# A hybrid block: two FFNs around gated recurrence and pooling branches

A Trainium2 kernel in Tile, and a series of changes to it. Each change is traced through the code, then its result is given.

The kernel runs one feed-forward network, a mixer with a gated recurrence (`hgrn`) and a pooling branch, and a second feed-forward network with a final norm. Large products use seven block products (`pair`, for two weights, and `tok`), each operand split into a high and a low F32R part and multiplied three ways by `mm3`. Tiles come from the tags "a", "w", "q", "u" and "h" with the slot counts of `ROOM`, and PSUM banks from those of `BANKS`. In the mixer, `among` runs the 12 steps of a head and, after each step, a share of the parts (the False yields) of the pairs beside it, under a manual schedule that keeps TensorE in code order. A `pair` without `third` leaves its last two products in `waiting`, and the next `flushed()`, mostly the next pair's, runs them.

## The inputs

The reference program's inputs, by name, type and shape:

~~~text
x: float32 [1, 1024, 1024]
p: float32 [1, 1, 1024, 256]
ffn1_norm: float32 [1, 1024]
ffn1_w1: float32 [1, 1024, 2816]
ffn1_w3: float32 [1, 1024, 2816]
ffn1_w2: float32 [1, 2816, 1024]
mix_norm: float32 [1, 1024]
w_in: float32 [1, 1024, 6656]
hgrn_lb: float32 [2, 1024]
hgrn_onorm: float32 [1, 1024]
w_branch_a: float32 [1, 1024, 1024]
pool_w: float32 [1, 4, 128, 128]
pool_scale: float32 [1, 512]
w_branch_b: float32 [1, 512, 1024]
w_out: float32 [1, 1024, 1024]
ffn2_norm: float32 [1, 1024]
ffn2_w1: float32 [1, 1024, 2816]
ffn2_w3: float32 [1, 1024, 2816]
ffn2_w2: float32 [1, 2816, 1024]
ple_norm: float32 [1, 1024]
ple_w_gate: float32 [1, 1024, 1024]
ple_w_proj: float32 [1, 256, 1024]
ple_post_norm: float32 [1, 1024]
final_norm: float32 [1024]
~~~

## The kernel

This version passes the check below. Parts that the changes do not touch are left out, as marked.

~~~python
from contextlib import ExitStack
import concourse.bass as bass
import concourse.tile as tile
from concourse import mybir
from concourse._compat import with_exitstack
from concourse.masks import make_identity
F32 = mybir.dt.float32
F32R = mybir.dt.float32r
BF16 = mybir.dt.bfloat16
U32 = mybir.dt.uint32
U16 = mybir.dt.uint16
AF = mybir.ActivationFunctionType
ALU = mybir.AluOpType
P = 128
T = 1024
D = 1024
NT = T // P
KC = D // P
FC = 22
FP = FC // 2
HEADS = 8
NG = 4
HALF = 512
EPS = 1e-6
LEVELS = (1, 2, 4, 8, 16, 32, 64)
WARM = 34
ROOM = {"a": (1024, 28), "w": (1024, 12), "q": (1024, 4), "u": (512, 8), "h": (512, 5)}
BANKS = {"pA": 3, "pB": 1, "pC": 1, "aux": 3}
L, R = slice(0, HALF), slice(HALF, 2 * HALF)
@with_exitstack
def hybrid_block(ctx: ExitStack, tc: tile.TileContext, a: dict, out: bass.AP):
    nc = tc.nc
    const = ctx.enter_context(tc.tile_pool(name="const", bufs=1))
    sb = ctx.enter_context(tc.tile_pool(name="sb", bufs=1))
    psum = ctx.enter_context(tc.tile_pool(name="psum", bufs=1, space=bass.MemoryType.PSUM))
    dram = ctx.enter_context(tc.tile_pool(name="dram", bufs=1, space=bass.MemoryType.DRAM))
    n_names = [0]
    def name(s):
        n_names[0] += 1
        return f"{s}_{n_names[0]}"
    def t_(tag, s, dt=F32):
        n, bufs = ROOM[tag]
        return sb.tile([P, n], dt, tag=tag, name=name(s), bufs=bufs)
    def bank(tag, s=None):
        return psum.tile([P, HALF], F32, tag=tag, name=name(s or tag), bufs=BANKS[tag])
    def small(s, shape, dt=F32):
        return const.tile(list(shape), dt, tag=s, name=s, bufs=1)
    def in_dram(s, n=HALF):
        return dram.tile([P, n], F32, name=name(s))
    def add(o, x, y):
        nc.vector.tensor_tensor(o, x, y, ALU.add)
    def sub(o, x, y):
        nc.vector.tensor_tensor(o, x, y, ALU.subtract)
    def mul(o, x, y):
        nc.vector.tensor_tensor(o, x, y, ALU.mult)
    def pool_add(o, x, y):
        nc.gpsimd.tensor_tensor(o, x, y, ALU.add)
    def pool_sub(o, x, y):
        nc.gpsimd.tensor_tensor(o, x, y, ALU.subtract)
# ... lines 60 to 75 left out
    for t in range(16):
        nc.gpsimd.memset(invc[:, t : t + 1], 1.0 / (t + 1))
    def split(src, hi, lo):
        nc.scalar.copy(hi, src)
        nc.vector.tensor_tensor(lo, src, hi.bitcast(F32), ALU.subtract)
    def hilo(src, tag, s):
        n = src.shape[1]
        hi, lo = t_(tag, s + "h", F32R)[:, :n], t_(tag, s + "l", F32R)[:, :n]
        split(src, hi, lo)
        return hi, lo
    def hilo_half(src, tag, s):
        t = t_(tag, s, F32R)
        n = src.shape[1]
        hi, lo = t[:, :n], t[:, HALF : HALF + n]
        split(src, hi, lo)
        return hi, lo
    def halves(hl, m=HALF):
        n = hl[1].shape[1] // m
        return [(hl[0][:, c], hl[1][:, c]) for c in (slice(i * m, (i + 1) * m) for i in range(n))]
    behind, latest = [None], [None]
    def load(dst, src, at_once=False):
        with ExitStack() as turn:
            if behind[0] is not None and not at_once:
                turn.enter_context(tc.issue_after(behind[0]))
            latest[0] = nc.sync.dma_start(out=dst, in_=src).ins
        return dst
    def store(dst, src):
        latest[0] = nc.sync.dma_start(out=dst, in_=src).ins
    def mm3(ps, ah, al, bh, bl, first, last):
        kw = {"skip_group_check": True}
        nc.tensor.matmul(ps, ah, bh, start=first, stop=False, **kw)
        nc.tensor.matmul(ps, ah, bl, start=False, stop=False, **kw)
        nc.tensor.matmul(ps, al, bh, start=False, stop=last, **kw)
    def chunks(t, n=4):
        return [t[:, c * P : (c + 1) * P] for c in range(n)]
    stat_n = [0]
    def rstd(rs, ss, n):
        nc.vector.tensor_scalar(rs, ss, 1.0 / n, EPS, ALU.mult, ALU.add)
        nc.gpsimd.tensor_tensor(rs, rs, mhalf[:, : rs.shape[1]], ALU.pow)
    def stat(s, n=1):
        return const.tile([P, n], F32, tag=f"{s}{n}", name=name(s), bufs=4)
    def gain_rows(ap, tag="w"):
        return load(t_(tag, "gain"), ap.partition_broadcast(P))
# ... lines 119 to 123 left out
    NAMES = ("B11", "B21", "B22", "T1", "T2", "T3", "N4")
    def act_first(act, b11, b21):
        tile_ = t_("a", "x0h", F32R), t_("a", "x0l", F32R)
        for c, b in ((L, b11), (R, b21)):
            split(b, tile_[0][:, c], tile_[1][:, c])
        one, two = halves(tile_)
        act["B11"].append(one)
        act["B21"].append(two)
    def act_second(act, b11, b21, p12, b22, g, ng):
        t1, t3 = t_("w", "t1"), t_("w", "t3")
        nc.vector.scalar_tensor_tensor(t1[:, L], p12, g, b11, ALU.mult, ALU.subtract)
        nc.vector.scalar_tensor_tensor(t3[:, L], p12, ng, b22, ALU.mult, ALU.add)
        sub(t1[:, R], b22, t1[:, L])
        sub(t3[:, R], b21, t1[:, R])
        for t, names in ((t1, ("T1", "T2")), (t3, ("T3", "N4"))):
            for n_, hl in zip(names, halves(hilo(t, "a", "x" + names[0]))):
                act[n_].append(hl)
    def new_act():
        return {n_: [] for n_ in NAMES}
    def normed_rows(x, ts):
        res = []
        for t in ts:
            xn = t_("a", "xn")
            ss, rs = stat("ss"), stat("rs")
            nc.scalar.activation(xn, x[t], AF.Square, accum_out=ss)
            nc.vector.tensor_scalar(rs, ss, D * EPS, None, ALU.add)
            nc.gpsimd.tensor_tensor(rs, rs, mhalf[:, :1], ALU.pow)
            nc.scalar.mul(xn, x[t], rs[:, 0:1])
            res.append(xn)
        return res
    def turned(xn, kc, tag="aux"):
        ps = bank(tag, "tr")
        for t in range(4):
            nc.tensor.transpose(ps[:, t * P : (t + 1) * P], xn[t][:, kc * P : (kc + 1) * P], ident)
        return ps
    pow_last = [None]
    def scales(x, ts, whole=False):
        diag = t_("h", "diag")
        for i, t in enumerate(ts):
            ss, rs = stat("ss", 2), stat("rs")
            if whole:
                sq = t_("w", "sq")
                nc.scalar.activation(sq, x[t], AF.Square, accum_out=ss[:, 0:1])
                nc.vector.tensor_scalar(rs, ss[:, 0:1], D * EPS, None, ALU.add)
            else:
                for k, c in ((1, R), (0, L)):
                    sq = t_("h", "sq")
                    nc.scalar.activation(sq, x[t][:, c], AF.Square, accum_out=ss[:, k : k + 1])
                nc.vector.tensor_scalar(rs, ss[:, 0:1], ss[:, 1:2], D * EPS, ALU.add, ALU.add)
            pow_last[0] = nc.gpsimd.tensor_tensor(rs, rs, mhalf[:, :1], ALU.pow).ins
            nc.vector.tensor_scalar(
                diag[:, i * P : (i + 1) * P], ident, rs[:, 0:1], None, ALU.mult
            )
        return diag
    def turned_by(x, ts, diag, kc, tag="aux"):
        ps = bank(tag, "tr")
        for i, t in enumerate(ts):
            c = slice(i * P, (i + 1) * P)
            nc.tensor.matmul(
                ps[:, c], x[t][:, kc * P : (kc + 1) * P], diag[:, c], start=True, stop=True
            )
        return ps
    def norm_act(x, which, tr="aux", beside=None):
# ... lines 187 to 191 left out
        def rows():
            xn.extend([scales(x, range(4), True)] if beside else normed_rows(x, range(4)))
        def first():
            for kc in range(KC):
                ps = turned_by(x, range(4), xn[0], kc, tr) if beside else turned(xn, kc, tr)
                b1[kc] = t_(("u", "h")[kc >= 6], "b1")
                if beside and kc % 2:
                    nc.vector.tensor_scalar(b1[kc], ps, g[:, kc : kc + 1], None, ALU.mult)
                else:
                    nc.scalar.mul(b1[kc], ps, g[:, kc : kc + 1])
                if kc % 2:
                    act_first(act, b1[kc - 1], b1[kc])
        def second():
            ts = range(4, 8)
            diag = scales(x, ts)
            yield True
            b22 = []
            for kc in range(1, KC, 2):
                if kc % 4 == 1:
                    both = t_("q", "b22")
                    b22.extend((both[:, L], both[:, R]))
                nc.scalar.mul(b22[kc // 2], turned_by(x, ts, diag, kc), g[:, kc : kc + 1])
                act["B22"].append(hilo_half(b22[kc // 2], "a", "x3"))
            yield True
            for kc in range(0, KC, 2):
                p12 = turned_by(x, ts, diag, kc)
                act_second(act, b1[kc], b1[kc + 1], p12, b22[kc // 2], g[:, kc : kc + 1],
                           ng[:, kc : kc + 1])
                yield True
                if beside:
                    beside(kc)
        return act, rows, first, second
    SIDES = {
# ... lines 225 to 228 left out
    def flushed():
        while waiting:
            yield from waiting.pop(0)()
    def flush():
        for _ in flushed():
            pass
    def pair(wa, wb, act, tiles, on11, on22, on21, on12, lead=False, late=False,
             third=False, raws=(None, None, None)):
        c1, c2, c3 = tiles
        w = {}
        def product(i, ps, start):
            s, b = SIDES[i]
            hi, lo = w[s]
            for k in range(4):
                c = slice(k * P, (k + 1) * P)
                mm3(ps, hi[:, c], lo[:, c], *act[b][k], start and k == 0, k == 3)
                yield False
        def raw(src, s):
            return load(t_("w", s), src)
        def sums(ra, rb):
            s = t_("w", "s1")
            pool_add(s[:, L], rb[:, L], rb[:, R])
            pool_sub(s[:, R], s[:, L], ra[:, L])
            w["S1"], w["S2"] = halves(hilo(s, "w", "ws"))
            w["A22"] = hilo_half(rb[:, R], "w", "wd")
            pool_sub(rb[:, L], ra[:, L], rb[:, L])
            pool_sub(rb[:, R], ra[:, R], s[:, R])
            w["S3"], w["S4"] = halves(hilo(rb, "w", "wt"))
        if raws[2]:
            w["A11"], w["A12"] = raws[2]
        else:
            ra = raws[0] or raw(wa, "ra")
            w["A11"], w["A12"] = halves(hilo(ra, "a" if lead else "w", "wa"))
        yield True
        if not late:
            sums(ra, raws[1] or raw(wb, "rb"))
        yield True
        pa, pc = bank("pA"), bank("pC")
        yield from product(1, pa, True)
        yield from product(2, pc, True)
        nc.scalar.copy(c1, pc)
        add(c1, c1, pa)
        on11(c1)
        yield True
        if late:
            sums(raws[2] and raws[0] or raw(wa, "ra"), raws[1] or raw(wb, "rb"))
        yield True
        if third:
            pb = bank("pB")
            yield from product(3, pb, True)
            nc.scalar.copy(c2, pb)
            yield True
        yield from flushed()
        pb = bank("pB")
        yield from product(6, pa, False)
        if third:
            add(c2, c2, pa)
        else:
            nc.scalar.copy(c2, pa)
        yield from product(5, pb, True)
        yield from product(7, pa, False)
        nc.scalar.copy(c3, pa)
        add(c3, c3, pb)
        on22(c3)
        if third:
            add(c2, c2, pb)
        def rest():
            yield from product(4, pa, False)
            on21(pa)
            if not third:
                yield from product(3, pb, False)
                add(c2, c2, pb)
            on12(c2)
        waiting.append(rest)
    def steps(it, n=9):
        for end in it:
            n -= end
            if not n:
                return
    LEADS = 3
    starts, leads = [], []
    begun = []
    def run_pair(*args, raws=(None, None, None), **kw):
        if not starts:
            yield from pair(*args, **kw)
            return
        late = not begun or len(leads) == LEADS - 1
        third = bool(begun) and len(leads) < LEADS - 1
        leads.append(pair(*args, **kw, lead=True, late=late, third=third, raws=raws))
        if len(leads) < LEADS:
            return
        second = starts.pop()
        for it in leads:
            steps(it, 1)
        if not begun:
            begun.append(True)
            steps(leads[0], 2)
            steps(leads[1], 2)
# ... lines 327 to 329 left out
            while leads:
                steps(leads.pop(0))
            return
        steps(leads[0], 1)
# ... lines 334 to 346 left out
        while leads:
            steps(leads.pop(0))
    ORDER = (1, 2, 5, 6, 3, 7, 4)
    TOK_TAGS = ("pA", "pA", "pA", "pB"), ("pC", "aux", "aux", "aux")
    def tok(items, lhs, rhs, read, between={}, ahead=2):
        banks = [None] * 4, [None] * 4
        def operands(of, i, qs):
            return sum((of(i, q) for q in (qs if isinstance(qs, tuple) else (qs,))), [])
        sides = {lhs: ([], 2), rhs: ([], ahead)}
        def trace(of, at):
            if at < len(items):
                sides[of][0].append(operands(of, *items[at]))
        for at in range(ahead):
            for of, (_, n) in sides.items():
                if at < n:
                    trace(of, at)
        for at, (i, q) in enumerate(items):
            for of, (_, n) in sides.items():
                trace(of, at + n)
            ls, rs = (made.pop(0) for made, _ in sides.values())
            line = int(i in (2, 5, 3))
            start = i in (1, 2, 5) and not any(i == p for p, _ in items[:at])
            last = not any(i == p for p, _ in items[at + 1 :])
            for j in range(4):
# ... lines 371 to 373 left out
                c = slice(j * P, (j + 1) * P)
                for k, ((ah, al), (bh, bl)) in enumerate(zip(ls, rs)):
                    mm3(ps, ah[:, c], al[:, c], bh, bl, start and k == 0, last and k == len(ls) - 1)
                if last:
                    read(i, j, ps)
# ... lines 379 to 385 left out
            def silu(t):
                nc.scalar.activation(t, t, AF.Silu)
            def on12(t):
                silu(t)
                mul(g2, g2, c3)
                chunk.append((g1, g2))
                if len(chunk) == 2:
                    sums(c // 2)
# ... lines 394 to 398 left out
        def sums(p):
            (a11, a21), (a12, a22) = chunk
            chunk.clear()
            s1, s2, s3, s4 = (t_("h", f"gs{i}") for i in range(4))
            add(s1, a21, a22)
            sub(s2, s1, a11)
            sub(s3, a11, a21)
            sub(s4, a12, s2)
            for n_, t in (
                ("A11", a11), ("A12", a12), ("A22", a22),
                ("S1", s1), ("S2", s2), ("S3", s3), ("S4", s4),
            ):
                c = slice((p % 2) * HALF, (p % 2 + 1) * HALF)
                store(gs[n_][p // 2][:, c], t)
# ... lines 413 to 417 left out
    QUARTERS = ("B11", "B12", "B21", "B22")
    def weight_sums(w, to, q, c):
        b11, b12, b21, b22 = (
            load(t_("h", "q" + n_), w[q][i][:, c]) for i, n_ in enumerate(QUARTERS)
        )
        t1 = t_("h", "qT1")
        sub(t1, b12, b11)
        sub(b12, b22, b12)
        sub(b22, b22, t1)
        sub(b21, b21, b22)
        for n_, t in (("T1", t1), ("T2", b22), ("T3", b12), ("N4", b21)):
            store(to[n_][q][:, c], t)
    def sums_of(w, to, at):
        todo = [(q, c) for q in range(2) for c in (L, R)]
        return {c: (lambda t=t: weight_sums(w, to, *t)) for c, t in zip(at, todo)}
# ... lines 433 to 435 left out
        def cols(q):
            return slice(0, HALF if q == 5 else 2 * HALF)
# ... lines 438 to 454 left out
        def lhs(i, q):
            c = cols(q)
            s = load(t_("a", "gr")[:, c], gs[SIDES[i][0]][q][:, c])
            return halves(hilo(s, "a" if i in (7, 4) else "w", "g"))
        def rhs(i, q):
            b = SIDES[i][1]
            t = side(b, q)
            res = halves(hilo(t, "w", "w2"))
            if b == "T2":
                n4 = there["N4", q] = side("B21", q)
                sub(n4, n4, t)
            if (i, q) in ((1, 3), (2, 3)):
                for t in range(4 * i - 4, 4 * i):
                    x[t] = load(t_("q" if t < 4 else "a", "x"), x_src[t])
            return res
        def read(i, j, ps):
            for t, d in {
                1: ((j, L),), 2: ((j, L),), 6: ((j, R),), 5: ((4 + j, R),), 3: ((j, R),),
                7: ((4 + j, R),), 4: ((4 + j, L),),
            }[i]:
                xs = x[t][:, d]
                nc.vector.scalar_tensor_tensor(xs, ps, 0.5, xs, ALU.mult, ALU.add)
# ... lines 477 to 499 left out
    def two_halves(s, n):
        return [[in_dram(f"{s}{i}_{half}") for half in range(2)] for i in range(n)]
# ... lines 502 to 510 left out
    warm = sb.tile([P, HALF], BF16, tag="h", name="warm", bufs=ROOM["h"][1])
# ... lines 512 to 519 left out
    def pw(j, i):
        r = t_("q", "pw")
        load(r.rearrange("p (k n) -> p k n", k=2), pw_src[j][:, :, i * HALF : (i + 1) * HALF])
        return r
    e_ss = small("e_ss", [P, NT, 2])
    def embed(ts):
        for t in ts:
            c = slice((t % 4) * P, (t % 4 + 1) * P)
            for d, b in enumerate(("pB", "aux")):
                ps = bank(b)
                for k in range(2):
                    (ph, pl), (wh, wl) = parts[2 + t // 4][k], parts[d][k]
                    mm3(ps, ph[:, c], pl[:, c], wh, wl, k == 0, k == 1)
                e = t_("u", "e")
                nc.scalar.copy(e, ps)
                store(e_dram[t][:, d * HALF : (d + 1) * HALF], e)
# ... lines 536 to 569 left out
    def to_next(which):
        def rows(x):
            mix["act"], rows, mix["first"], mix["second"] = norm_act(x, which)
            rows()
        def go(x):
            mix["first"]()
            for t in range(4):
                store(x_dram[t], x[t])
        return rows, go
    def rest_of(x):
        def second():
            yield from mix["second"]()
            for t in range(4, NT):
                store(x_dram[t], x[t])
        starts.append(second())
        return mix["act"]
    x = ffn_down([a["x"][t * P : (t + 1) * P, :] for t in range(NT)], a["ffn1_w2"], gs_dram,
                 to_next(1))
    act = rest_of(x)
    onorm = load(small("onorm", [P, HEADS]), a["hgrn_onorm"])
    pscale = load(small("pscale", [P, NG]), a["pool_scale"])
    w_in = a["w_in"]
# ... lines 592 to 594 left out
    Q, F, V, OG, PU, GA, GB = 0, 8, 16, 24, 32, 36, 44
    heads = {}
    def qf_pair(h):
        qk, f = [t_("q", "qk") for _ in range(2)], [t_("u", "f") for _ in range(2)]
        heads[h] = qk, f
        made = set()
        def k_(half):
            if half in made:
                nc.scalar.activation(qk[half][:, R], f[half], AF.Copy, scale=-1.0, bias=1.0)
            made.add(half)
        def q_(half):
            def go(q):
                k = qk[half][:, R]
                nc.scalar.activation(k, q, AF.Sigmoid)
                mul(q, q, k)
                k_(half)
            return go
        def f_(half):
            def go(src):
                nc.scalar.activation(f[half], src, AF.Sigmoid)
                nc.vector.tensor_scalar(
                    f[half], f[half], lb1[:, h : h + 1], lb[:, h : h + 1], ALU.mult, ALU.add
                )
                k_(half)
            return go
        yield from run_pair(w_in[Q + h], w_in[F + h], act, (qk[0][:, L], qk[1][:, L], f[1]),
                 q_(0), f_(1), f_(0), q_(1))
    def out_pair(wa, wb, act_, done):
        c1, c2, c3, c4 = (t_("u", "o") for _ in range(4))
        yield from run_pair(
            wa, wb, act_, (c1, c2, c3),
            lambda s: done(0, 0, c1, c1), lambda s: done(1, 1, c3, c3),
            lambda ps: done(1, 0, c4, ps), lambda s: done(0, 1, c2, c2),
        )
    v_there = set()
    def v_pair(h):
        def done(i, half, t, src):
            if src is not t:
                nc.scalar.copy(t, src)
            store(v_dram[h + i][half], t)
            v_there.add((h + i, half))
        yield from out_pair(w_in[V + h], w_in[V + h + 1], act, done)
    og_there, og_last = set(), [None]
    def og_pair(h):
        def done(i, half, t, src):
            if src is not t:
                nc.scalar.activation(t, src, AF.Sigmoid)
                mul(t, t, src)
            else:
                s = t_("h", "sg")
                nc.scalar.activation(s, t, AF.Sigmoid)
                mul(t, t, s)
            store(og_dram[h + i][half], t)
            og_there.add((h + i, half))
        yield from out_pair(w_in[OG + h], w_in[OG + h + 1], act, done)
    def gate_pair(at, j, dst):
        def done(i, half, t, src):
            nc.scalar.activation(t, src, AF.Sigmoid)
            store(dst[j + i][half], t)
        yield from out_pair(w_in[at + j], w_in[at + j + 1], act, done)
    means, pooled = [], []
    def beside_means(it):
        for part in it:
            yield part
            while means and next(means[0], 0) == 0:
                means.pop(0)
        while means:
            for _ in means.pop(0):
                pass
    def pool_means(g, u):
        win = 2 << g
        cur, sh = u, 1
        while sh < win:
            both = t_("w", "pw")
            nxt = [both[:, L], both[:, R]]
            for half in range(2):
                c, n = cur[half], nxt[half]
                add(n[:, sh:], c[:, sh:], c[:, :-sh])
                if half == 0:
                    nc.vector.tensor_copy(n[:, :sh], c[:, :sh])
                else:
                    add(n[:, :sh], c[:, :sh], cur[0][:, HALF - sh :])
                yield
            cur = nxt
            sh *= 2
        mul(cur[0][:, :win], cur[0][:, :win], invc[:, :win])
        sub(u[0][:, :win], cur[0][:, :win], u[0][:, :win])
        for half in range(2):
            lo = 0 if half else win
            nc.vector.scalar_tensor_tensor(
                u[half][:, lo:], cur[half][:, lo:], 1.0 / win, u[half][:, lo:],
                ALU.mult, ALU.subtract,
            )
            yield
        pooled.append((g, u))
    def pool_maps():
        r = t_("h", "pwr")
        load(r.rearrange("p (g d) -> p g d", g=NG), a["pool_w"].rearrange("g c d -> c g d"))
        wh, wl = hilo_half(r, "w", "pwhl")
        todo = [(g, half, u[half]) for g, u in pooled for half in range(2)]
        pooled.clear()
        parts = [hilo_half(todo[0][2], "w", "pb")]
        yield False
        for i, (g, half, u) in enumerate(todo):
            gc = slice(g * P, (g + 1) * P)
            if i + 1 < len(todo):
                parts.append(hilo_half(todo[i + 1][2], "w", "pb"))
            ps = bank("aux")
            mm3(ps, wh[:, gc], wl[:, gc], *parts.pop(0), True, True)
            nc.scalar.mul(u, ps, pscale[:, g : g + 1])
            store(m_dram[g][half], u)
            yield False
    def pool_pair(g):
        got = {}
        def done(i, half, t, src):
            if src is not t:
                nc.scalar.copy(t, src)
            got[i, half] = t
            for k in range(2):
                if (k, 0) in got and (k, 1) in got:
                    means.append(pool_means(g + k, [got.pop((k, 0)), got.pop((k, 1))]))
        yield from out_pair(w_in[PU + g], w_in[PU + g + 1], act, done)
    states = {}
    decays = [lbr[:, i, :4] for i in range(2)]
    def view(t, offset, dims):
        return bass.AP(t.tensor, t.offset + offset, [list(t.ap[0])] + dims)
    def hgrn(h, half):
        qk, f = heads[h][0][half], heads[h][1][half]
        q, k = qk[:, L], qk[:, R]
        qc, kc = chunks(q), chunks(k)
        sc = scores[half]
        yield
        ps = bank("aux")
        for p_, k_, q_ in zip(chunks(ps), kc, qc):
            nc.tensor.matmul(p_, k_, q_, start=True, stop=True)
        mul(q, q, f)
        nc.vector.copy_predicated(
            sc, ident.bitcast(U32).unsqueeze(1).to_broadcast([P, 4, P]),
            ps.rearrange("p (c t) -> p c t", c=4),
        )
        tots = {1: f}
        tot = t_("h", "tot")
        for hh in LEVELS:
            yield
            n = 64 // hh
            ps = bank("aux").rearrange("p (c x) -> p c x", c=4)
            m = 64 if hh == 64 else P
            for c in range(4):
                right = qc[c].rearrange("p (a two h) -> p a two h", two=2, h=hh)[:, :, 1, :]
                nc.tensor.matmul(ps[:m, c, :64], kc[c][:, :m], right, start=True, stop=True)
            na = HALF // (2 * hh)
            both = view(qk, hh, [[HALF - hh, 2], [2 * hh, na], [1, hh]])
            by = view(tots[hh], 0, [[1, 2], [2, na], [0, hh]])
            mul(both, both, by)
            if hh < 32:
                s4 = sc.rearrange("p c (a two h) -> p c a two h", two=2, h=hh)[:, :, :, 1, :]
                nc.vector.copy_predicated(
                    s4,
                    masks[hh].bitcast(U16).unsqueeze(1).unsqueeze(3).to_broadcast([P, 4, n, hh]),
                    ps[:, :, :64].rearrange("p c (a h) -> p c a h", h=hh),
                )
            else:
                for a_ in range(n):
                    rows = slice(2 * hh * a_, 2 * hh * a_ + hh)
                    nc.scalar.copy(
                        sc[rows, :, 2 * hh * a_ + hh : 2 * hh * (a_ + 1)],
                        ps[rows, :, hh * a_ : hh * (a_ + 1)],
                    )
            at = HALF - HALF // hh
            pv = tots[hh].rearrange("p (a two) -> p a two", two=2)
            tots[2 * hh] = decays[half] if hh == 64 else tot[:, at : at + na]
            mul(tots[2 * hh], pv[:, :, 0], pv[:, :, 1])
            if hh == 4:
                assert (h, half) in v_there
                v = load(t_("h", "v"), v_dram[h][half], True)
        yield
        ps = bank("aux")
        for p_, v_ in zip(chunks(ps), chunks(v)):
            nc.tensor.transpose(p_, v_, ident)
        nc.scalar.copy(v, ps)
        vc = chunks(v)
        need = 4 - half
        yield
        ps = bank("aux")
        for p_, a_ in zip(chunks(ps)[:need], kc):
            nc.tensor.transpose(p_, a_, ident)
        nc.scalar.copy(k[:, : need * P], ps[:, : need * P])
        assert (h, half) in og_there
        og = load(t_("h", "og"), og_dram[h][half], True)
        og_last[0] = latest[0]
        yield
        ps = bank("aux")
        for p_, a_, b_ in zip(chunks(ps)[:need], kc, vc):
            nc.tensor.matmul(p_, a_, b_, start=True, stop=True)
        befores = []
        state = states.get(h)
        for c, (s_, p_) in enumerate(zip(chunks(f), chunks(ps))):
            befores.append(state)
            if c == need:
                break
            if state is None:
                nc.vector.tensor_copy(s_, p_)
            else:
                nc.vector.scalar_tensor_tensor(
                    s_, state, decays[half][:, c : c + 1], p_, ALU.mult, ALU.add
                )
            state = s_
        states[h] = state
        yield
        ps = bank("aux")
        for c, p_ in enumerate(chunks(ps)):
            s_ = befores[c]
            nc.tensor.matmul(p_, sc[:, c, :], vc[c], start=True, stop=s_ is None)
            if s_ is not None:
                nc.tensor.matmul(p_, qc[c], s_, start=False, stop=True)
        rs = const.tile([P, 4], F32, tag="rso", name=name("rso"), bufs=2)
        for c, (o_, p_) in enumerate(zip(qc, chunks(ps))):
            nc.scalar.activation(o_, p_, AF.Square, accum_out=rs[:, c : c + 1])
        rstd(rs, rs, P)
        nc.vector.tensor_tensor(
            q.rearrange("p (c t) -> p c t", c=4), ps.rearrange("p (c t) -> p c t", c=4),
            rs.unsqueeze(2).to_broadcast([P, 4, P]), ALU.mult,
        )
        def turn():
            ps = bank("aux")
            for p_, a_ in zip(chunks(ps), qc):
                nc.tensor.transpose(p_, a_, ident)
            nc.vector.scalar_tensor_tensor(og, ps, onorm[:, h : h + 1], og, ALU.mult, ALU.mult)
            store(o_dram[h][half], og)
        turns.append(turn)
    GROUPS = 12
    turns = []
    def head(h):
        two = [hgrn(h, half) for half in range(2)]
        for it in two:
            next(it)
        for i in range(GROUPS):
            for it in two:
                next(it, None)
            if i in (1, 2) and turns:
                turns.pop(0)()
            yield
    def among(its, groups, n):
        parts = (p for it in its for p in it if not p)
        done = 0
        for i, _ in enumerate(groups, 1):
            while done * GROUPS < i * n:
                next(parts, None)
                done += 1
        for _ in parts:
            pass
    PAIR = 28
    def around(first, acts, *its):
        yield first
        next(acts)
        for it in its[:-1]:
            yield it
        next(acts)
        yield its[-1]
    more = {
        0: lambda: (pool_pair(0), beside_means(qf_pair(1)), pool_maps(),
                    gate_pair(GB, 0, gb_dram)),
        2: lambda: (pool_pair(2), beside_means(qf_pair(3)), pool_maps(),
                    gate_pair(GB, 2, gb_dram)),
        4: lambda: (qf_pair(5), gate_pair(GB, 4, gb_dram), gate_pair(GB, 6, gb_dram)),
        6: lambda: (qf_pair(7), gate_pair(GA, 0, ga_dram), gate_pair(GA, 2, ga_dram)),
        7: lambda: around(gate_pair(GA, 4, ga_dram), act_b(), gate_pair(GA, 6, ga_dram), flushed(),
                          branch_b(0)),
    }
    for it in (v_pair(0), qf_pair(0), og_pair(0)):
        steps(it)
    m_parts = []
    def act_b():
        behind[0] = latest[0]
        for g in range(NG):
            m = t_("q", "m")
            for half, c in enumerate((L, R)):
                load(m[:, c], m_dram[g][half])
            m_parts.append(halves(hilo(m, "a", "m")))
        m_last, behind[0] = latest[0], None
        yield True
        behind[0] = m_last
        yield True
    def branch_b(j):
        r = load(t_("w", "rw")[:, :HALF], a["w_branch_b"][j])
        wh, wl = hilo_half(r, "w", "wb")
        for half, cols in enumerate((L, R)):
            gb = load(t_("u", "gb"), gb_dram[j][half])
            ps = bank("pA", "yb")
            for i, g in enumerate((0, 2, 1, 3)):
                c = slice(i * P, (i + 1) * P)
                mm3(ps, wh[:, c], wl[:, c], *m_parts[g][half], i == 0, i == 3)
                yield False
            mul(gb, ps, gb)
            store(yb_dram[j][half], gb)
    with tc.manual_schedule(engines={nc.tensor.engine}):
        for h in range(HEADS):
            its = more[h]() if h in more else (v_pair(h + 1), qf_pair(h + 1), og_pair(h + 1))
            among(its, head(h), (74 if h == 7 else 3 * PAIR + 5 * (h in (0, 2))))
        while turns:
            turns.pop(0)()
    behind[0] = og_last[0]
    act_a = new_act()
    def load_act(i):
        b1, b2 = t_("q", "b1"), t_("q", "b2")
        for b, half in ((b1, 0), (b2, 1)):
            for c, at in ((L, 2 * i), (R, 2 * i + 1)):
                load(b[:, c], o_dram[at][half])
        b11, b21, b12, b22 = b1[:, L], b1[:, R], b2[:, L], b2[:, R]
        def put(names, hl):
            for n_, p in zip(names, halves(hl)):
                act_a[n_].append(p)
        put(("B11", "B21"), hilo(b1, "a", "x0"))
        act_a["B22"].append(hilo_half(b22, "a", "x3"))
        sub(b11, b12, b11)
        sub(b12, b22, b12)
        sub(b22, b22, b11)
        sub(b21, b21, b22)
        put(("T1", "N4"), hilo(b1, "a", "xT1"))
        put(("T3", "T2"), hilo(b2, "a", "xT3"))
    for j in range(1, KC):
        steps(branch_b(j))
        if j % 2:
            load_act(j // 2)
    behind[0] = latest[0]
    for j in range(0, KC, 2):
        def done(i, half, t, src, j=j):
            both = t_("q", "gy")
            ga = load(both[:, L], ga_dram[j + i][half])
            yb = load(both[:, R], yb_dram[j + i][half])
            mul(t, src, ga)
            add(t, t, yb)
            store(y_dram[j + i][half], t)
        steps(out_pair(a["w_branch_a"][j], a["w_branch_a"][j + 1], act_a, done))
    flush()
    def tok_sides(act_of, w, ws):
        f32 = {}
        def side(n_, q):
# ... lines 933 to 936 left out
            elif n_ == "S3":
                t = side("A11", q)
                sub(t, t, side("A21", q))
            elif n_ == "S1":
                side("S3", q)
                t = side("A21", q)
                add(t, t, side("A22", q))
            elif n_ == "S2":
                t = t_("w", "s2")
                sub(t, side("A22", q), side("S3", q))
            elif n_ == "S4":
                t = side("A12", q)
                sub(t, t, side("S2", q))
            f32[n_, q] = t
            return t
        def lhs(i, q):
            n_ = SIDES[i][0]
            res = halves(hilo(side(n_, q), "a", "y"))
            if n_ == "S2":
                side("S4", q)
            return res
        def rhs(i, q):
            n_ = SIDES[i][1]
            src = w[q][QUARTERS.index(n_)] if n_ in QUARTERS else ws[n_][q]
            return halves(hilo(load(t_("a", "r" + n_), src), "w", "wo"))
        return lhs, rhs
    PLACES = {"A11": (0, 0), "A21": (0, 1), "A12": (1, 0), "A22": (1, 1)}
    def y_of(n_, q):
        odd, half = PLACES[n_]
        t = t_("a", "y")
        for i, c in enumerate((L, R)):
            load(t[:, c], y_dram[4 * q + 2 * i + odd][half])
        return t
    x = [None] * NT
    def read(i, j, ps):
        for t, d in {
            1: ((j, L),), 2: ((j, L),), 6: ((j, R),), 5: ((4 + j, R),), 3: ((j, R),),
            7: ((4 + j, R),), 4: ((4 + j, L),),
        }[i]:
            if x[t] is None:
                x[t] = load(t_("q" if t < 4 else "a", "x"), x_dram[t])
            add(x[t][:, d], ps, x[t][:, d])
    rows_2, go_2 = to_next(2)
    tok([(i, q) for q in range(2) for i in (1, 2)] + [(i, q) for i in ORDER[2:] for q in range(2)],
        *tok_sides(y_of, a["w_out"], wo_dram), read,
        {(3, 1): lambda: rows_2(x), (7, 1): lambda: go_2(x)}, 4)
    act = rest_of(x)
    behind[0] = None
# ... lines 985 to 987 left out
    def gate_rows(x):
        rows["xn"] = normed_rows(x, range(4))
    def turned_rows(x, half=0):
        ts = range(4 * half, 4 * half + 4)
        xn = scales(x, ts) if half else rows["xn"]
        names = ("A21", "A22") if half else ("A11", "A12")
        for q in range(2):
            for n_ in names:
                rows[n_, q] = t_("a", "b")
            for i, c in enumerate((L, R)):
                for odd, n_ in enumerate(names):
                    kc = 4 * q + 2 * i + odd
                    ps = turned_by(x, ts, xn, kc) if half else turned(xn, kc)
                    nc.scalar.mul(rows[n_, q][:, c], ps, gains[:, 3, kc : kc + 1])
    x = ffn_down(x_dram, a["ffn2_w2"], gs_dram, (gate_rows, turned_rows))
    gf = gain_rows(a["final_norm"], "a")
# ... lines 1004 to 1012 left out
        def add_on():
            mul(s, s, en)
            add(xc, xc, s)
            nc.scalar.activation(s, xc, AF.Square, accum_out=ssf[:, t, d : d + 1])
            n_done[t] += 1
            return final if n_done[t] == 2 else gained
        def gained():
            first_of[t] = d
            mul(xc, xc, gf[:, c])
        def final():
            rs = stat("rs")
            add(rs, ssf[:, t, 0:1], ssf[:, t, 1:2])
            rstd(rs, rs, D)
            of = (L, R)[first_of[t]]
            nc.scalar.mul(x[t][:, of], x[t][:, of], rs[:, 0:1])
            nc.vector.scalar_tensor_tensor(xc, xc, rs[:, 0:1], gf[:, c], ALU.mult, ALU.mult)
            for c_ in (of, c):
                store(out[t * P : (t + 1) * P, c_], x[t][:, c_])
        return add_on
    first_of = {}
    def go_on(new=None):
        todo = later[:]
        later[:] = [new] if new else []
        for f in todo:
            if more := f():
                later.append(more)
# ... lines 1039 to 1066 left out
    def cols(w):
        k, c = w.shape
        w = w.reshape(k // (2 * P), 2, P, c // P, P)
        return w.transpose(3, 2, 1, 0, 4).reshape(c // P, P, k)
    def quarters(w):
        k = w.shape[0]
        w = w.reshape(k // (4 * P), 2, 2, P, 2, HALF)
        return w.transpose(0, 2, 4, 3, 1, 5).reshape(k // (4 * P), 4, P, 2 * HALF)
    def w2(w):
        w = np.concatenate([w, w[: 2 * P]]).reshape(6 * 4 * P, D)
        return quarters(w)
# ... lines 1078 to 1100 left out
def kernel(**inputs):
# ... lines 1102 to 1106 left out
    aps = {
        k: nc.dram_tensor(
# ... lines 1109 to 1112 left out
    out = nc.dram_tensor("out_0_dram", (T, D), mybir.dt.from_np(np.dtype("float32")), kind="ExternalOutput").ap()
# ... lines 1114 to 1118 left out
~~~

## The check

Each version is built for the chip and then run in the instruction-level simulator with its race detector on. The run must end, and the outputs must be finite and agree with the reference within bounds. A version can fail by a data race (a PSUM bank conflict among them), a semaphore race, a deadlock, NaN or inf, wrong values, a read of memory that it has not written, or a refusal by the build. The simulator fills memory that was never written with NaN and refuses most reads of bytes that still belong to an earlier tile. Tile gives a tile its slot at its first write; tiles of one tag take their slots in the order in which the code first writes them, while other ready work may be reordered; a deadlock over slots is found when the kernel is built.

## Change 1, to the kernel above

~~~diff
--- before.py
+++ after.py
@@ -264,8 +264,9 @@
             sums(ra, raws[1] or raw(wb, "rb"))
         yield True
         pa, pc = bank("pA"), bank("pC")
-        yield from product(1, pa, True)
-        yield from product(2, pc, True)
+        for _ in zip(product(1, pa, True), product(2, pc, True)):
+            yield False
+            yield False
         nc.scalar.copy(c1, pc)
         add(c1, c1, pa)
         on11(c1)
@@ -693,7 +694,7 @@
         wh, wl = hilo_half(r, "w", "pwhl")
         todo = [(g, half, u[half]) for g, u in pooled for half in range(2)]
         pooled.clear()
-        parts = [hilo_half(todo[0][2], "w", "pb")]
+        parts = [hilo_half(u, "w", "pb") for _, _, u in todo[:3]]
         yield False
         for i, (g, half, u) in enumerate(todo):
             gc = slice(g * P, (g + 1) * P)
@@ -704,6 +705,13 @@
             nc.scalar.mul(u, ps, pscale[:, g : g + 1])
             store(m_dram[g][half], u)
             yield False
+    def maps_beside(it):
+        maps = pool_maps()
+        for n, part in enumerate(it):
+            yield part
+            if n == 16:
+                next(maps)
+        yield from maps
     def pool_pair(g):
         got = {}
         def done(i, half, t, src):
@@ -841,8 +849,9 @@
             while done * GROUPS < i * n:
                 next(parts, None)
                 done += 1
-        for _ in parts:
-            pass
+        for k, _ in enumerate(parts):
+            if k in (1, 4) and turns:
+                turns.pop(0)()
     PAIR = 28
     def around(first, acts, *its):
         yield first
@@ -852,10 +861,10 @@
         next(acts)
         yield its[-1]
     more = {
-        0: lambda: (pool_pair(0), beside_means(qf_pair(1)), pool_maps(),
-                    gate_pair(GB, 0, gb_dram)),
-        2: lambda: (pool_pair(2), beside_means(qf_pair(3)), pool_maps(),
-                    gate_pair(GB, 2, gb_dram)),
+        0: lambda: (pool_pair(0), beside_means(qf_pair(1)),
+                    maps_beside(gate_pair(GB, 0, gb_dram))),
+        2: lambda: (pool_pair(2), beside_means(qf_pair(3)),
+                    maps_beside(gate_pair(GB, 2, gb_dram))),
         4: lambda: (qf_pair(5), gate_pair(GB, 4, gb_dram), gate_pair(GB, 6, gb_dram)),
         6: lambda: (qf_pair(7), gate_pair(GA, 0, ga_dram), gate_pair(GA, 2, ga_dram)),
         7: lambda: around(gate_pair(GA, 4, ga_dram), act_b(), gate_pair(GA, 6, ga_dram), flushed(),
@@ -866,6 +875,7 @@
     m_parts = []
     def act_b():
         behind[0] = latest[0]
+        ms = []
         for g in range(NG):
             m = t_("q", "m")
             for half, c in enumerate((L, R)):
~~~

The change interleaves products 1 and 2, splits three `todo` entries ahead, starts `pool_maps` inside `gate_pair` through `maps_beside`, and pops `turns` in the tail of `among`. Two things are to be checked: whether each `parts.pop(0)` yields the split of its iteration's `u`, and whether `gate_pair`'s "o" tiles get "u" slots without waiting on later TensorE work while `pooled` tiles are held.

`parts` starts with three splits while the loop still appends `todo[i + 1]`. Iteration 3 of 4 pops a second split of entry 1 instead of entry 3, a fault of values.

Tag "u" has 8 slots. Beside head 0, `gate_pair` finds four held by `pooled` tiles until `yield from maps`, which follows the whole gate. Two hold head 0's `f`, last read by `nc.tensor.matmul(p_, qc[c], s_, start=False, stop=True)` in step 12. One holds head 1's `f[1]`. `c1` takes the eighth, is stored and freed, and `flushed()` writes head 1's `f[0]` there. All 8 are held when `nc.scalar.copy(c2, pa)` needs one.

That copy must read `pa` before `product(7, pa, False)` accumulates into it. Product 7 is parts 81 to 84, and `among` with 89 reaches part 82 before step 12. TensorE keeps code order, so step 12, the maps and head 1 stand behind product 7, product 7 behind `c2`, and `c2` behind them. The build meets this circle before any value is computed.

Verdict: it deadlocks.

Result: the version deadlocked.

~~~text
DeadlockException: Deadlock detected!
Tile tot_1279_6689 (needed by I-6759, InstTensorTensor from kernel.py::55) is waiting for a slot of tag 'h' of pool 'sb' (bufs=5); all of that tag's slots are held by og_1254_6505, og_1256_6512, tot_1277_6681, v_1204_6176, v_1206_6186.
Tile o_1236_6421 (needed by I-6579, InstTensorCopy from kernel.py::288) is waiting for a slot of tag 'u' of pool 'sb' (bufs=8); all of that tag's slots are held by f_1072_5491, f_1073_5492, f_1209_6207, f_1210_6208, o_1181_6025, o_1182_6026, o_1183_6027, o_1184_6028.
[cut]
~~~

## Change 2, to the kernel above

~~~diff
--- before.py
+++ after.py
@@ -264,8 +264,9 @@
             sums(ra, raws[1] or raw(wb, "rb"))
         yield True
         pa, pc = bank("pA"), bank("pC")
-        yield from product(1, pa, True)
-        yield from product(2, pc, True)
+        for _ in zip(product(1, pa, True), product(2, pc, True)):
+            yield False
+            yield False
         nc.scalar.copy(c1, pc)
         add(c1, c1, pa)
         on11(c1)
@@ -693,12 +694,13 @@
         wh, wl = hilo_half(r, "w", "pwhl")
         todo = [(g, half, u[half]) for g, u in pooled for half in range(2)]
         pooled.clear()
-        parts = [hilo_half(todo[0][2], "w", "pb")]
-        yield False
+        parts = [hilo_half(u, "w", "pb") for _, _, u in todo[:3]]
+        for _ in range(5):
+            yield False
         for i, (g, half, u) in enumerate(todo):
             gc = slice(g * P, (g + 1) * P)
-            if i + 1 < len(todo):
-                parts.append(hilo_half(todo[i + 1][2], "w", "pb"))
+            if i + 3 < len(todo):
+                parts.append(hilo_half(todo[i + 3][2], "w", "pb"))
             ps = bank("aux")
             mm3(ps, wh[:, gc], wl[:, gc], *parts.pop(0), True, True)
             nc.scalar.mul(u, ps, pscale[:, g : g + 1])
@@ -841,8 +843,9 @@
             while done * GROUPS < i * n:
                 next(parts, None)
                 done += 1
-        for _ in parts:
-            pass
+        for k, _ in enumerate(parts):
+            if k in (1, 4) and turns:
+                turns.pop(0)()
     PAIR = 28
     def around(first, acts, *its):
         yield first
@@ -890,7 +893,7 @@
     with tc.manual_schedule(engines={nc.tensor.engine}):
         for h in range(HEADS):
             its = more[h]() if h in more else (v_pair(h + 1), qf_pair(h + 1), og_pair(h + 1))
-            among(its, head(h), (74 if h == 7 else 3 * PAIR + 5 * (h in (0, 2))))
+            among(its, head(h), (66 if h == 7 else 3 * PAIR + 9 * (h in (0, 2))))
         while turns:
             turns.pop(0)()
     behind[0] = og_last[0]
~~~

The change interleaves products 1 and 2, keeps three splits ahead in `pool_maps` after five yields, pops `turns` in the tail of `among`, and alters its part counts. Two things are to be checked: whether each `parts.pop(0)` yields the split of its iteration's `u`, taken before `u` is overwritten, and whether the "pb" tiles get "w" slots without waiting on later matmuls.

`todo` has 4 entries, two groups by two halves. `parts` starts as the splits of entries 0, 1 and 2, and `i + 3 < len(todo)` holds only at iteration 0, which appends entry 3. The pops give 0, 1, 2, 3. The first `nc.scalar.mul(u, ps, pscale[:, g : g + 1])` comes after that append, so all four splits read an unscaled `u`.

`pool_maps` writes one `pwhl` and four `pb` tiles in "w". The `qf_pair` before it wrote ten, of which `ra`, `rb` and `s1` are freed without any matmul, as are the `pw` tiles of `pool_means`; seven and five make 12 of 12. `gate_pair` asks for its tiles afterwards, so no `pb` waits on a later matmul.

The interleaved products use `pa` and `pc`, 2 KiB each. By the Trainium skill's page "PSUM — Partial Sum Buffer", a start flag clears bits only in its own bank. `pool_maps` has 9 parts, matching the 9 added. Only head 7 has a tail, 72 parts against 66, and its two turns exist by then.

Verdict: it passes the check.

Result: the version passed the check.

## Change 3, on top of change 2

~~~diff
--- before.py
+++ after.py
@@ -695,8 +695,7 @@
         todo = [(g, half, u[half]) for g, u in pooled for half in range(2)]
         pooled.clear()
         parts = [hilo_half(u, "w", "pb") for _, _, u in todo[:3]]
-        for _ in range(5):
-            yield False
+        yield False
         for i, (g, half, u) in enumerate(todo):
             gc = slice(g * P, (g + 1) * P)
             if i + 3 < len(todo):
@@ -706,6 +705,13 @@
             nc.scalar.mul(u, ps, pscale[:, g : g + 1])
             store(m_dram[g][half], u)
             yield False
+    def maps_beside(it):
+        maps = pool_maps()
+        for n, part in enumerate(it):
+            yield part
+            if n == 16:
+                next(maps)
+        yield from maps
     def pool_pair(g):
         got = {}
         def done(i, half, t, src):
@@ -725,11 +731,18 @@
         q, k = qk[:, L], qk[:, R]
         qc, kc = chunks(q), chunks(k)
         sc = scores[half]
+        hl = t_("w", "qkk")
+        nc.vector.scalar_tensor_tensor(hl[:, R], q, -2.0, k, ALU.mult, ALU.mult)
+        hi, lo = hl[:, L].bitcast(F32R), hl[:, R].bitcast(F32R)
+        nc.scalar.copy(hi, hl[:, R])
+        sub(lo, hl[:, R], hl[:, L])
+        mul(q, q, f)
         yield
         ps = bank("aux")
-        for p_, k_, q_ in zip(chunks(ps), kc, qc):
-            nc.tensor.matmul(p_, k_, q_, start=True, stop=True)
-        mul(q, q, f)
+        by = mhalf[:, :1].bitcast(F32R).to_broadcast([P, P])
+        kw = {"skip_group_check": True}
+        nc.tensor.matmul(ps, by, hi, start=True, stop=False, **kw)
+        nc.tensor.matmul(ps, by, lo, start=False, stop=True, **kw)
         nc.vector.copy_predicated(
             sc, ident.bitcast(U32).unsqueeze(1).to_broadcast([P, 4, P]),
             ps.rearrange("p (c t) -> p c t", c=4),
@@ -826,15 +839,20 @@
         turns.append(turn)
     GROUPS = 12
     turns = []
+    begun_heads = {}
+    def begin_head(h):
+        begun_heads[h] = [hgrn(h, half) for half in range(2)]
+        for it in begun_heads[h]:
+            next(it)
     def head(h):
-        two = [hgrn(h, half) for half in range(2)]
-        for it in two:
-            next(it)
+        two = begun_heads.pop(h)
         for i in range(GROUPS):
             for it in two:
                 next(it, None)
             if i in (1, 2) and turns:
                 turns.pop(0)()
+            if i == GROUPS - 1 and h + 1 < HEADS:
+                begin_head(h + 1)
             yield
     def among(its, groups, n):
         parts = (p for it in its for p in it if not p)
@@ -855,10 +873,10 @@
         next(acts)
         yield its[-1]
     more = {
-        0: lambda: (pool_pair(0), beside_means(qf_pair(1)), pool_maps(),
-                    gate_pair(GB, 0, gb_dram)),
-        2: lambda: (pool_pair(2), beside_means(qf_pair(3)), pool_maps(),
-                    gate_pair(GB, 2, gb_dram)),
+        0: lambda: (pool_pair(0), beside_means(qf_pair(1)),
+                    maps_beside(gate_pair(GB, 0, gb_dram))),
+        2: lambda: (pool_pair(2), beside_means(qf_pair(3)),
+                    maps_beside(gate_pair(GB, 2, gb_dram))),
         4: lambda: (qf_pair(5), gate_pair(GB, 4, gb_dram), gate_pair(GB, 6, gb_dram)),
         6: lambda: (qf_pair(7), gate_pair(GA, 0, ga_dram), gate_pair(GA, 2, ga_dram)),
         7: lambda: around(gate_pair(GA, 4, ga_dram), act_b(), gate_pair(GA, 6, ga_dram), flushed(),
@@ -866,6 +884,7 @@
     }
     for it in (v_pair(0), qf_pair(0), og_pair(0)):
         steps(it)
+    begin_head(0)
     m_parts = []
     def act_b():
         behind[0] = latest[0]
@@ -893,7 +912,7 @@
     with tc.manual_schedule(engines={nc.tensor.engine}):
         for h in range(HEADS):
             its = more[h]() if h in more else (v_pair(h + 1), qf_pair(h + 1), og_pair(h + 1))
-            among(its, head(h), (66 if h == 7 else 3 * PAIR + 9 * (h in (0, 2))))
+            among(its, head(h), (66 if h == 7 else 3 * PAIR + 4 * (h in (0, 2))))
         while turns:
             turns.pop(0)()
     behind[0] = og_last[0]
~~~

The change computes `hgrn`'s diagonal scores from a split product and broadcast `mhalf`, begins each head after the first during the one before, and runs `pool_maps` beside `gate_pair`. Two things are to be checked: whether the matmuls on `hi` and `lo` leave each token's q·k sum on the diagonal, and whether `gate_pair`'s "o" tiles get "u" slots without waiting on later TensorE work.

`hl[:, R]` becomes q·(-2.0)·k, before `mul(q, q, f)`, and is split into `hi` and `lo`. The stationary operand is `mhalf`, the exponent that `rstd` gives to `ALU.pow`, -0.5, broadcast to 128 columns. Each row of `ps` then holds the channel sum of q·k for every token, and the `ident` predicate keeps the diagonal. The arithmetic of this place holds.

Tag "u" has 8 slots. When `gate_pair` runs beside head 0, four hold `pooled` tiles and two head 0's `f`. Head 1's `f[1]` holds the seventh. `c1` uses the eighth, is stored and freed, and `flushed()` fills it with head 1's `f[0]`.

`nc.scalar.copy(c2, pa)` now finds no slot, and `product(7, pa, False)` must wait for it to read `pa`. Product 7 begins at part 81; with 88 parts `among` emits 81 of them before step 12. Head 0's `f` is last read by step 12's matmuls, head 1's by its own head, and the `pooled` tiles are freed by maps after the gate. All that work is behind product 7 on TensorE, so the circle closes.

Verdict: it deadlocks.

Result: the version deadlocked.

~~~text
DeadlockException: Deadlock detected!
Tile o_1238_6425 (needed by I-6583, InstTensorCopy from kernel.py::288) is waiting for a slot of tag 'u' of pool 'sb' (bufs=8); all of that tag's slots are held by f_1072_5491, f_1073_5492, f_1211_6211, f_1212_6212, o_1183_6029, o_1184_6030, o_1185_6031, o_1186_6032.
Tile tot_1281_6691 (needed by I-6761, InstTensorTensor from kernel.py::55) is waiting for a slot of tag 'h' of pool 'sb' (bufs=5); all of that tag's slots are held by og_1256_6506, og_1258_6513, tot_1279_6686, v_1206_6177, v_1208_6187.
[cut]
~~~

## Change 4, on top of change 2

~~~diff
--- before.py
+++ after.py
@@ -695,8 +695,7 @@
         todo = [(g, half, u[half]) for g, u in pooled for half in range(2)]
         pooled.clear()
         parts = [hilo_half(u, "w", "pb") for _, _, u in todo[:3]]
-        for _ in range(5):
-            yield False
+        yield False
         for i, (g, half, u) in enumerate(todo):
             gc = slice(g * P, (g + 1) * P)
             if i + 3 < len(todo):
@@ -706,6 +705,13 @@
             nc.scalar.mul(u, ps, pscale[:, g : g + 1])
             store(m_dram[g][half], u)
             yield False
+    def maps_beside(it):
+        maps = pool_maps()
+        for n, part in enumerate(it):
+            yield part
+            if n == 16:
+                next(maps)
+        yield from maps
     def pool_pair(g):
         got = {}
         def done(i, half, t, src):
@@ -843,9 +849,8 @@
             while done * GROUPS < i * n:
                 next(parts, None)
                 done += 1
-        for k, _ in enumerate(parts):
-            if k in (1, 4) and turns:
-                turns.pop(0)()
+        for _ in parts:
+            pass
     PAIR = 28
     def around(first, acts, *its):
         yield first
@@ -893,7 +898,7 @@
     with tc.manual_schedule(engines={nc.tensor.engine}):
         for h in range(HEADS):
             its = more[h]() if h in more else (v_pair(h + 1), qf_pair(h + 1), og_pair(h + 1))
-            among(its, head(h), (66 if h == 7 else 3 * PAIR + 9 * (h in (0, 2))))
+            among(its, head(h), (74 if h == 7 else 3 * PAIR + 5 * (h in (0, 2))))
         while turns:
             turns.pop(0)()
     behind[0] = og_last[0]
~~~

The change cuts the opening yields of `pool_maps` to one, adds an uncalled `maps_beside`, drains the tail of `among` without popping `turns`, and restores the earlier part counts. Two things are to be checked: whether every `turn` runs before a later "h" tile needs the slot of its `og`, and whether the three early "pb" splits get "w" slots without waiting on later matmuls.

Each `hgrn` appends its `turn` in step 12, two per head. `head(h + 1)` pops one at `i` = 1 and one at `i` = 2. When the new head's two `tot` tiles are first written at `i` = 1, the two `og` tiles make four of 5 "h" slots. The two `v` tiles load at `i` = 3, after both pops, and new `og` tiles at `i` = 9, after `tot` is last read at `i` = 7. Part counts are 84 or 89, equal to what `among` is given, and 72 against 74 for head 7. The tail is empty, so nothing is lost by not popping there, and `while turns:` runs head 7's two.

`pool_maps` writes one `pwhl` and three `pb` before its single opening yield, then a fourth `pb` in iteration 0. The preceding `qf_pair` keeps at most seven "w" tiles for matmuls, so 12 of 12 suffice, and `gate_pair` starts after `pool_maps` ends. The appends use `i + 3`, so the pops give entries 0, 1, 2, 3 in order. `maps_beside` is never called.

Verdict: it passes the check.

Result: the version passed the check.

## Change 5, on top of change 4

~~~diff
--- before.py
+++ after.py
@@ -689,7 +689,7 @@
             yield
         pooled.append((g, u))
     def pool_maps():
-        r = t_("h", "pwr")
+        r = t_("w", "pwr")[:, :HALF]
         load(r.rearrange("p (g d) -> p g d", g=NG), a["pool_w"].rearrange("g c d -> c g d"))
         wh, wl = hilo_half(r, "w", "pwhl")
         todo = [(g, half, u[half]) for g, u in pooled for half in range(2)]
@@ -709,7 +709,7 @@
         maps = pool_maps()
         for n, part in enumerate(it):
             yield part
-            if n == 16:
+            if n == 24:
                 next(maps)
         yield from maps
     def pool_pair(g):
@@ -860,10 +860,10 @@
         next(acts)
         yield its[-1]
     more = {
-        0: lambda: (pool_pair(0), beside_means(qf_pair(1)), pool_maps(),
-                    gate_pair(GB, 0, gb_dram)),
-        2: lambda: (pool_pair(2), beside_means(qf_pair(3)), pool_maps(),
-                    gate_pair(GB, 2, gb_dram)),
+        0: lambda: (pool_pair(0), beside_means(qf_pair(1)),
+                    maps_beside(gate_pair(GB, 0, gb_dram))),
+        2: lambda: (pool_pair(2), beside_means(qf_pair(3)),
+                    maps_beside(gate_pair(GB, 2, gb_dram))),
         4: lambda: (qf_pair(5), gate_pair(GB, 4, gb_dram), gate_pair(GB, 6, gb_dram)),
         6: lambda: (qf_pair(7), gate_pair(GA, 0, ga_dram), gate_pair(GA, 2, ga_dram)),
         7: lambda: around(gate_pair(GA, 4, ga_dram), act_b(), gate_pair(GA, 6, ga_dram), flushed(),
@@ -898,7 +898,7 @@
     with tc.manual_schedule(engines={nc.tensor.engine}):
         for h in range(HEADS):
             its = more[h]() if h in more else (v_pair(h + 1), qf_pair(h + 1), og_pair(h + 1))
-            among(its, head(h), (74 if h == 7 else 3 * PAIR + 5 * (h in (0, 2))))
+            among(its, head(h), (66 if h == 7 else 3 * PAIR + 4 * (h in (0, 2))))
         while turns:
             turns.pop(0)()
     behind[0] = og_last[0]
~~~

The change moves `pwr` from "h" to "w", calls `maps_beside` around `gate_pair` with `pool_maps` begun after its yield `n == 24`, and lowers the counts given to `among`. Two things are to be checked: whether `pwr`, "pwhl" and the "pb" tiles fit "w" beside the pair's weights, and whether `gate_pair`'s "o" tiles get "u" slots without waiting on later TensorE work while `pooled` tiles are held.

`pool_maps` begins after the gate's yield 24, counted from 0 with the True yields, the first of product 5. There it adds `pwr`, `pwhl` and three `pb` tiles, 5 in "w". The gate keeps at most seven weight tiles for matmuls: two `wa`, two `ws`, one `wd`, two `wt`. That is 12 of 12, and `pwr` is free before the fourth `pb`.

Tag "u" has 8 slots. During `gate_pair(GB, 0, gb_dram)` the four `pooled` tiles are held until the stores to `m_dram`, in the maps after the gate. Head 0's two `f` tiles are held until step 12 reads them as states. Head 1's `f[1]` is the seventh. `c1` is written, stored and freed; then `flushed()` writes head 1's `f[0]`, the eighth.

`nc.scalar.copy(c2, pa)` has no slot. `product(7, pa, False)` overwrites what that copy reads and waits for it. Of 88 parts, 81 are emitted before step 12, and part 81 is product 7's first. In TensorE's code order step 12, the maps and head 1 all follow it, so no slot is ever freed and the build deadlocks.

Verdict: it deadlocks.

Result: the version deadlocked.

~~~text
DeadlockException: Deadlock detected!
Tile tot_1277_6683 (needed by I-6753, InstTensorTensor from kernel.py::55) is waiting for a slot of tag 'h' of pool 'sb' (bufs=5); all of that tag's slots are held by og_1254_6502, og_1256_6509, tot_1275_6675, v_1204_6173, v_1206_6183.
Tile o_1236_6421 (needed by I-6565, InstTensorCopy from kernel.py::288) is waiting for a slot of tag 'u' of pool 'sb' (bufs=8); all of that tag's slots are held by f_1072_5491, f_1073_5492, f_1209_6207, f_1210_6208, o_1181_6025, o_1182_6026, o_1183_6027, o_1184_6028.
[cut]
~~~

## Change 6, on top of change 4

~~~diff
--- before.py
+++ after.py
@@ -860,10 +860,10 @@
         next(acts)
         yield its[-1]
     more = {
-        0: lambda: (pool_pair(0), beside_means(qf_pair(1)), pool_maps(),
-                    gate_pair(GB, 0, gb_dram)),
-        2: lambda: (pool_pair(2), beside_means(qf_pair(3)), pool_maps(),
-                    gate_pair(GB, 2, gb_dram)),
+        0: lambda: (pool_pair(0), beside_means(qf_pair(1)),
+                    maps_beside(gate_pair(GB, 0, gb_dram))),
+        2: lambda: (pool_pair(2), beside_means(qf_pair(3)),
+                    maps_beside(gate_pair(GB, 2, gb_dram))),
         4: lambda: (qf_pair(5), gate_pair(GB, 4, gb_dram), gate_pair(GB, 6, gb_dram)),
         6: lambda: (qf_pair(7), gate_pair(GA, 0, ga_dram), gate_pair(GA, 2, ga_dram)),
         7: lambda: around(gate_pair(GA, 4, ga_dram), act_b(), gate_pair(GA, 6, ga_dram), flushed(),
@@ -898,7 +898,7 @@
     with tc.manual_schedule(engines={nc.tensor.engine}):
         for h in range(HEADS):
             its = more[h]() if h in more else (v_pair(h + 1), qf_pair(h + 1), og_pair(h + 1))
-            among(its, head(h), (74 if h == 7 else 3 * PAIR + 5 * (h in (0, 2))))
+            among(its, head(h), (66 if h == 7 else 3 * PAIR + 4 * (h in (0, 2))))
         while turns:
             turns.pop(0)()
     behind[0] = og_last[0]
~~~

The change calls `maps_beside` around `gate_pair`, so `pool_maps` begins inside that pair and finishes after it, and lowers the counts given to `among`. Two things are to be checked: whether `gate_pair`'s "o" tiles get "u" slots without waiting on later TensorE work while `pooled` tiles are held, and whether `pwr` fits the five "h" slots beside the `v` and `og` tiles of `hgrn`.

Tag "u" has 8 slots, and `out_pair` of `gate_pair(GB, 0, gb_dram)` writes its tiles as they are first needed. Four slots hold the `pooled` tiles, two head 0's `f`, one head 1's `f[1]`. `c1` takes the last, goes through `Sigmoid` and `store`, and frees it; `f_(0)`, run by `flushed()`, then writes head 1's `f[0]` there. `nc.scalar.copy(c2, pa)` finds all 8 held.

The copy reads `pa`, so `product(7, pa, False)` cannot start before it. The gate's first part is number 57 and product 7 is 81 to 84. With 88 parts, `among` emits part 81 after step 11. Step 12, which last reads head 0's `f`, comes behind it on TensorE, as do the maps, called by `yield from maps`, and head 1. Each possible slot for `c2` is freed only after matmuls behind product 7, and product 7 waits for `c2`.

`pwr` is written after step 10, when `tot` is done: two `v`, two `og` and `pwr` are 5 of 5 "h" slots. That place holds, but the build deadlocks over "u".

Verdict: it deadlocks.

Result: the version deadlocked.

~~~text
DeadlockException: Deadlock detected!
Tile tot_1277_6683 (needed by I-6753, InstTensorTensor from kernel.py::55) is waiting for a slot of tag 'h' of pool 'sb' (bufs=5); all of that tag's slots are held by og_1254_6502, og_1256_6509, tot_1275_6675, v_1204_6173, v_1206_6183.
Tile o_1236_6421 (needed by I-6579, InstTensorCopy from kernel.py::288) is waiting for a slot of tag 'u' of pool 'sb' (bufs=8); all of that tag's slots are held by f_1072_5491, f_1073_5492, f_1209_6207, f_1210_6208, o_1181_6025, o_1182_6026, o_1183_6027, o_1184_6028.
[cut]
~~~
